# A change to a kernel

A Trainium2 kernel in raw Bass. Each change is traced through the code before it is run; then its result is given, and at the end why.

## The inputs

From the reference program:

~~~python
D_MODEL = 2048
BATCH = 1
SEQ = 256
DEPTH = 1
MEM_LEN = 256
HEAD_DIM = 64
A_WIDTH = 3 * D_MODEL // 8
A_HEADS = A_WIDTH // HEAD_DIM
A_PATTERNS = ((128, 1), (512, 4), (2048, 16))
B_WIDTH = D_MODEL // 4
B_HEADS = B_WIDTH // HEAD_DIM
BLOCK_Q = 128
C_HEADS = 4
C_VW = 3 * D_MODEL // 8
C_DV = C_VW // C_HEADS
C_DK = C_DV // 2
C_KW = C_HEADS * C_DK
C_GATE_RANK = 16
C_GATE_TAU = 16.0
C_CHUNK = 64
MIX_WIDTH = A_WIDTH + B_WIDTH + C_VW
PROJ_SPLITS = (A_WIDTH, A_WIDTH, A_WIDTH, B_WIDTH, B_WIDTH, B_WIDTH, B_HEADS, C_KW, C_KW, C_VW, C_VW, C_GATE_RANK)
PROJ_WIDTH = sum(PROJ_SPLITS)
CROSS_HEADS = 4
CROSS_DH = 128
CROSS_WIDTH = CROSS_HEADS * CROSS_DH
D_FF = ((8 * D_MODEL // 3 + 127) // 128) * 128
CONV_W = 3
REL_BUCKETS = 32
REL_MAX_DIST = 2048
EPS = 1e-6
NSA_HEADS = 8
NSA_KV_GROUPS = 2
NSA_HPG = NSA_HEADS // NSA_KV_GROUPS
NSA_HEAD_DIM = 128
NSA_WIDTH = NSA_HEADS * NSA_HEAD_DIM
NSA_KV_WIDTH = NSA_KV_GROUPS * NSA_HEAD_DIM
CMP_BLOCK = 32
def setup_inputs(seed=0):
    out = dict(first_inputs(seed))
    for name, value in second_inputs(seed + 1).items():
        if name != "x":
            out[name + "_2"] = value
    return out
def setup_inputs(seed=0):
    import zlib
    import numpy as np
    out = dict(_drawn_inputs(seed))
    spreads = {}
    factors = {'mem_norm': 6.445,
     'f_bias': 46.784,
     'c_gate_b': 3.023,
     'norm_cross': 8.0,
     'conv_b': 5.035,
     'ln1_w_2': 4.812,
     'cmp_pe_k_2': 116.183,
     'cmp_pe_v_2': 97.764,
     'gdn_norm_w_2': 22.223,
     'ln2_w_2': 13.176,
     'ln_f_w_2': 21.877,
     'norm_ffn': 3.702,
     'rel_table_2': 10.739,
     'cmp_w1_k_2': 2.686}
    for name, (base, spread) in spreads.items():
        noise = np.random.default_rng([zlib.crc32(name.encode()), seed]).standard_normal(out[name].shape)
        drawn = base * np.exp(spread * noise) if base else spread * noise
        out[name] = jnp.asarray(drawn.astype(out[name].dtype))
    for name, factor in factors.items():
        out[name] = (out[name] * factor).astype(out[name].dtype)
    return out
~~~

## The kernel

This version passes the check below. Parts that the changes do not touch are left out, as marked.

~~~python
import numpy as np
from contextlib import ExitStack
import concourse.bass as bass
from concourse import mybir
F32 = mybir.dt.float32
F32R = mybir.dt.float32r
ACT = mybir.ActivationFunctionType
ALU = mybir.AluOpType
AX = mybir.AxisListType
P = 128
S = 256
TT = S // P
D = 2048
# ... lines 14 to 17 left out
CH = 512
ITEM = 2048
RAW = 4
SPL = 2
ROW = 2048
A_W, A_H, A_D = 768, 12, 64
# ... lines 24 to 26 left out
X_H, X_D = 4, 128
# ... lines 28 to 55 left out
def build(nc, t_in, out):
    ctx = ExitStack()
    with ctx:
        def sb(name, shape, dt=F32, c=ctx):
            return c.enter_context(nc.sbuf_tensor(name, shape, dt))
        def sem(name):
            return ctx.enter_context(nc.semaphore(name))
        pe_, act_, dve_ = nc.tensor, nc.scalar, nc.vector
        ident = sb("ident", [P, P])
        tri = sb("tri", [P, TT, S])
        gains = sb("gains", [P, 6, KD])
        st = sb("st", [P, 128])
        ones = sb("ones", [P, P])
        eps_c = st[:, 127:128]
# ... lines 70 to 83 left out
        raw_ready = [sem(f"raw_ready{i}") for i in range(RAW)]
# ... lines 85 to 88 left out
        evac = [sem("evac0"), sem("evac1")]
        at_end = {k: sem(f"{k}_stage") for k in ("act", "dve")}
        landed = {}
        stages = []
        class Gemm:
# ... lines 94 to 96 left out
            def __init__(self, name, lhs, kt0=0, evac_act=None, evac_dve=None, epi=None):
# ... lines 98 to 106 left out
                self.loop = self.n > 1 and self.ipc % RAW == 0
                self.ea, self.ed, self.epi = evac_act, evac_dve, epi
                self.tiles = range(TT)
                self.after_first = {}
                self.hidden_from = None
                self.needs = None
                self.lhs_from = None
                self.lhs_wait = {}
                self.norm = None
                self.done = 1
                self.ahead_of = {}
# ... lines 118 to 123 stand in the diff
                self.lhs_from, self.norm = stage.lhs_from, stage.norm
                stage.norm.gemm = self
                self.done = 2
            def chunks(self, e, body):
# ... lines 128 to 136 left out
            def load(self, e):
                def body(n, first):
                    for j in range(self.ipc):
                        i = self.b + n * self.ipc + j
                        if not (first and self.b + j < RAW):
                            e.wait_ge(lo_ready, (i - RAW + 1) * 2)
                        elif self.b == 0:
                            x_load(e, j)
                        e.dma_start(w_raw[:, (self.slot(n, j)) % RAW, 0:self.cols(j)],
                                    self.w[bass.ds(n * self.ipc + j, 1), :, 0:self.cols(j)].rearrange(
                                        "a p f -> p (a f)")).then_inc(raw_ready[self.slot(n, j) % RAW], 16)
                self.chunks(e, body)
# ... lines 149 to 157 left out
            def make_hi(self, e, n, j):
                i, s = self.b + n * self.ipc + j, self.slot(n, j)
                e.wait_ge(raw_ready[s % RAW], self.count(n, j) * 16)
                if not (isinstance(n, int) and i < SPL):
                    e.wait_ge(item_done, i - SPL + 1)
                for a, b in self.parts(j):
                    act_.activation(w_hi[:, s % SPL, a:b], w_raw[:, s % RAW, a:b], ACT.Copy).then_inc(hi_ready, 1)
            def make_lo(self, e, n, j):
                i, s = self.b + n * self.ipc + j, self.slot(n, j)
                for p, (a, b) in enumerate(self.parts(j)):
                    e.wait_ge(hi_ready, i * 2 + p + 1)
                    dve_.tensor_tensor(w_lo[:, s % SPL, a:b], w_raw[:, s % RAW, a:b],
                                       w_hi[:, s % SPL, a:b].bitcast(F32), ALU.subtract).then_inc(lo_ready, 1)
            def split(self, e, make, evacuate, epilogue):
                at = Gemm.every.index(self)
                k = "act" if make is Gemm.make_hi else "dve"
                def body(n, first):
                    for j in range(self.ipc):
# ... lines 176 to 181 left out
                        if first and j == 2 and self.norm:
                            if make is Gemm.make_hi:
                                self.norm.root(e, 1)
                            else:
                                self.norm.inverse(e, 1).then_inc(scaled, 1)
# ... lines 187 to 204 left out
            def out_act(self, e, n, tiles=range(TT)):
# ... lines 206 to 208 left out
                if self.both_act and 1 in tiles:
                    e.wait_ge(item_done, self.b + (n + 1) * self.ipc)
                    self.ea(e, n, 1)
            def out_dve(self, e, n, tiles=range(TT)):
                if self.both_act:
                    return
                if not self.ea and 0 in tiles:
                    e.wait_ge(tile0_done, self.c + n + 1)
                    self.ed(e, n, 0)
                if 1 in tiles:
                    e.wait_ge(item_done, self.b + (n + 1) * self.ipc)
                    self.ed(e, n, 1)
            def act(self, e):
# ... lines 222 to 228 stand in the diff
                w = self.width
                s = self.slot(n, j) % SPL
                i = self.b + n * self.ipc + j
                e.wait_ge(lo_ready, i * 2 + 1)
                if first and self.lhs_from is not None:
                    base, kt0 = self.lhs_from
                    pairs = (sum(self.kts[:j + 1]) - kt0 + 1) // 2
                    if pairs > 0:
                        e.wait_ge(turned_lo, base + pairs)
# ... lines 238 to 250 stand in the diff
                        wl = w_lo[:, s, k * w:(k + 1) * w]
                        xh, xl = self.tile(hi, kt, t), self.tile(lo, kt, t)
                        o = acc[t][:, 0:w]
                        pe_.matmul(o, xh, wh, start=kt == 0, stop=False)
                        pe_.matmul(o, xh, wl, start=False, stop=False)
                        mm = pe_.matmul(o, xl, wh, start=False, stop=kt == K - 1)
                    if t == TT - 1:
                        mm.then_inc(item_done, 1)
                    elif j == last:
                        mm.then_inc(tile0_done, 1)
                if j == last and len(self.tiles) == 1:
                    e.sem_inc(tile0_done, 1)
# ... lines 263 to 285 left out
        def rows_to(dst, width=CH, f=ACT.Copy, norm=None):
            def ea(e, n):
                if norm:
                    e.wait_ge(scaled, norm.ready)
                act_.activation(dst[:, 0, bass.ds(n * width, width)], acc[0][:, 0:width], f,
                                scale=norm.inv(0) if norm else 1.0).then_inc(evac[0], 1)
            def ed(e, n, t):
                o = dst[:, t, bass.ds(n * width, width)]
                if norm:
                    dve_.tensor_scalar(o, acc[t][:, 0:width], norm.inv(t), None, ALU.mult).then_inc(evac[t], 1)
                else:
                    dve_.tensor_copy(o, acc[t][:, 0:width]).then_inc(evac[t], 1)
            return ea, ed
        def add_to_x():
            def ed(e, n, t):
                xs = x[:, t, bass.ds(n * CH, CH)]
                dve_.tensor_tensor(xs, acc[t][:], xs, ALU.add).then_inc(evac[t], 1)
            return None, ed
        class Steps:
            def __init__(self, name, pe=None, act=None, dve=None, parts=1, pe_last=None):
                self.name = name
                self.f = {"pe": pe, "act": act, "dve": dve}
                self.parts = parts
                self.pe_last = pe_last
            def walk(self, k, e):
                if self.parts > 1 and self.f[k]:
                    yield from self.f[k](e)
                elif self.parts > 1:
                    for _ in range(self.parts):
                        yield
                elif self.f[k]:
                    self.f[k](e)
                    yield
                else:
                    yield
            def run(self, k, e):
                for _ in self.walk(k, e):
                    pass
        fenced = {k: sem(f"{k}_fence") for k in ("act", "dve")}
        fences = [0]
        class Together:
# ... lines 327 to 347 left out
            def done(self, k, i):
# ... lines 349 to 352 left out
            def wait_done(self, e, k, works):
                last = max(works, key=lambda d: self.through[k][d])
                if self.done(k, last):
                    e.wait_ge(*self.done(k, last))
# ... lines 357 to 372 left out
            def run(self, k, e):
                items = [(g, n, j) for g in self.gemms for n in range(g.n) for j in range(g.ipc)]
                at = Gemm.every.index(self.gemms[-1])
                ahead = items + [(g, 0, 0) for g in Gemm.every[at + 1:at + 2]]
                make = Gemm.make_hi if k == "act" else Gemm.make_lo
                work, done = self.pieces(k, e), 0
# ... lines 379 to 385 stand in the diff
                        if j == 0 and q:
                            (g0, n0, _) = items[q - 1]
                            if not g0.own_out:
                                (g0.out_act if k == "act" else g0.out_dve)(e, n0, (1,) if g0.first_out else (0, 1))
                        if self.gemms[0].done <= q + 1 < len(ahead):
# ... lines 391 to 393 left out
                        if j == g.ipc - 1 and g.first_out and not g.own_out:
                            (g.out_act if k == "act" else g.out_dve)(e, n, (0,))
                    while done < len(slots) and slots[done] <= q:
# ... lines 397 to 407 left out
        def to_lhs(src, n, hi, lo, kt0=0, gain=None):
# ... lines 409 to 421 left out
            def act(e):
                for p in range(n // 2):
# ... lines 424 to 428 left out
                    else:
                        for i in (2 * p, 2 * p + 1):
                            ins = act_.activation(hi[:, kt0 + i, :], b[:, (i % 2) * S:(i % 2 + 1) * S], ACT.Copy,
                                                  scale=gain[:, i:i + 1])
# ... lines 433 to 455 left out
        def to_tiles(pairs, scale=None, banks=None, per=4, ready=None, paired=False):
# ... lines 457 to 475 left out
            def act(e):
                for i, (src, dst) in enumerate(pairs):
# ... lines 478 to 481 left out
                    act_.activation(dst, bank, ACT.Copy,
                                    scale=1.0 if scale is None else scale[i]).then_inc(tr_out, 1)
# ... lines 484 to 490 left out
        squared = sem("squared")
        scaled = sem("scaled")
        norms = [0]
        class Norm:
# ... lines 495 to 498 left out
            def inv(self, t):
                c = 64 + self.base + t
                return st[:, c:c + 1]
            def of(self, src, row):
                self.src, self.row = src, row
            def root(self, e, t):
                act_.activation(self.row(t), self.src[:, t, :], ACT.Square, accum_out=st[:, t:t + 1])
                e.drain()
                act_.activation(st[:, 2 + t:3 + t], st[:, t:t + 1], ACT.Sqrt, scale=1.0 / D,
                                bias=eps_c).then_inc(squared, 1)
            def inverse(self, e, t):
                e.wait_ge(squared, self.base + t + 1)
                return dve_.reciprocal(self.inv(t), st[:, 2 + t:3 + t])
        a_gained, a_summed, a_squares, a_scale = [sem(n) for n in (
            "along_gained", "along_summed", "along_squares", "along_second")]
        alongs = [0, 0, 0]
        class Along:
            def __init__(self, gemm, gain, junk, row=None, turns_=True, hi=h_hi, lo=h_lo, banks=(4, 5), block=None,
                         ready=None):
# ... lines 518 to 534 left out
            def out(self, e, c):
                for t in range(TT):
                    e.wait_ge(evac[t], self.gemm.c + c + 1)
            def squares(self, e, c, at=80):
                if at == 80:
                    self.added(e, c)
                else:
                    e.wait_ge(a_gained, self.gained + c + 1)
                e.drain()
                for t in range(TT):
                    col = at + t * 4 + c
                    ins = act_.activation(self.junk[:, t * CH:(t + 1) * CH], self.block(t, c), ACT.Square,
                                          accum_out=st[:, col:col + 1])
                if self.row is not None and at == 80:
                    ins.then_inc(a_squares, 1)
                elif c == self.blocks - 1:
                    ins.then_inc(a_done, 1)
            def gain_x(self, e, c):
                e.wait_ge(a_squares, self.gained + c + 1)
# ... lines 554 to 557 left out
            def turn(self, e, c, pairs=None):
                if self.row is None:
                    self.added(e, c)
                else:
                    e.wait_ge(a_gained, self.gained + c + 1)
# ... lines 563 to 589 left out
            def summed(self, e, at, to):
                return dve_.tensor_reduce(st[:, to:to + TT], st[:, at:at + TT * 4].rearrange("p (t c) -> p t c", t=TT),
                                          AX.X, ALU.add)
            def root(self, e):
                e.wait_ge(a_summed, self.sums + 1)
                act_.activation(st[:, 98:100], st[:, 96:98], ACT.Sqrt, scale=1.0 / D,
                                bias=eps_c).then_inc(squared, TT)
                if self.row is not None:
                    e.wait_ge(a_scale, self.seconds + 1)
                    act_.activation(st[:, 102:104], st[:, 100:102], ACT.Sqrt, scale=1.0 / D,
                                    bias=eps_c).then_inc(squared, TT)
            def inverse(self, e):
                e.wait_ge(a_done, self.sums + 1)
# ... lines 603 to 605 left out
                ins.then_inc(a_summed, 1)
                one = self.first or self.norm
                e.wait_ge(squared, one.base + TT)
# ... lines 609 to 611 left out
                if self.row is not None:
# ... lines 613 to 615 left out
                    e.sem_inc(a_scale, 1)
                    e.sem_inc(scaled, TT)
                    two = 64 + self.norm.base
                    e.wait_ge(squared, self.norm.base + TT)
# ... lines 620 to 623 left out
                e.sem_inc(scaled, TT)
        a_done = sem("along_squared")
        def norm_to_lhs(name, src, rows, hi, lo, gain, need=None):
# ... lines 627 to 640 left out
            def dve(e):
                td(e)
                norm.gemm.make_lo(e, 0, 1)
                norm.inverse(e, 0).then_inc(scaled, 1)
# ... lines 645 to 657 left out
        class Unit:
            def __init__(self, q, k, v, blocks, scale, bias=None, kw=P, extra=None, gate=None, first=True,
                         last=True, part=(0, P), hi=None, lo=None, row=None):
# ... lines 661 to 669 left out
        def attention(name, units, L, PT, need=None, needs={}, pe_needs={}, v_need=None, scores_first=False):
# ... lines 671 to 740 left out
            def act(e):
                for i in range(N + 4):
# ... lines 743 to 749 left out
                    if i < N:
                        u = units[i]
                        e.wait_ge(s_max, ub + i + 1)
                        for n, (qt, kts, at) in enumerate(u.seg):
                            a = L[:, i % 2, at:at + len(kts) * u.kw]
                            ins = act_.activation(a, a, ACT.Exp, bias=st[:, 16 + 8 * (i % 2) + n:17 + 8 * (i % 2) + n],
                                                  accum_out=st[:, 18 + 8 * (i % 2) + n:19 + 8 * (i % 2) + n])
# ... lines 757 to 821 left out
        def load(e, name, dst, src, after=None, pe_last=None):
            if name not in landed:
                landed[name] = sem("in_" + name)
            if after is not None:
                for k in at_end:
                    e.wait_ge(at_end[k], after)
                e.wait_ge(*pe_last)
            e.dma_start(dst, src).then_inc(landed[name], 16)
        def got(e, name, loads=1):
            if name not in landed:
                landed[name] = sem("in_" + name)
            e.wait_ge(landed[name], 16 * loads)
# ... lines 834 to 836 left out
        def in_blocks(name, src, n, kt0, lhs_of, ready, each=1, banks=None):
            base = turns[0]
            turns[0] += n // 2
            blocks = n // (2 * each)
# ... lines 841 to 917 left out
        la = tt1f[:, 3512:3512 + LAW]
        la_t = tt1f[:, 3512 + LAW:3512 + 2 * LAW]
        SMALL_L = 5
# ... lines 921 to 926 stand in the diff
                load(e, "toe_tables", tadd[i], t_in[f"toe_add{i}"])
            load(e, "small1", w_s1, t_in["w_small1"])
# ... lines 929 to 935 stand in the diff
            e.wait_ge(toe_out, 2)
            for rows, row in ((row1, tsum[0]), (row2, tsum[1])):
                e.dma_start(rows, row).then_inc(toe_dma, 16)
# ... lines 939 to 943 left out
        pool_steps.append(first_pool)
# ... lines 945 to 949 left out
        def toe_dve(e):
            got(e, "toe_tables", 6)
            for i in range(2):
                e.wait_ge(toe_mm, i + 1)
                dve_.tensor_tensor(tsum[i], wk[2 + i][0:(A_H, N_H)[i], 0:TOE], tadd[i], ALU.add).then_inc(toe_out, 1)
# ... lines 955 to 957 left out
        class Mix:
            norm = Norm()
            blocks = D // CH
            base = turns[0]
            turns[0] += KD // 2
            lhs_from = (base, 0)
# ... lines 964 to 976 left out
        def mix_hi(c):
            def f(e):
                for p in (2 * c, 2 * c + 1):
                    e.wait_ge(turned, Mix.base + p + 1)
                    for i in (2 * p, 2 * p + 1):
                        ins = act_.activation(h_hi[:, i, :], wk[p % len(wk)][:, (i % 2) * S:(i % 2 + 1) * S], ACT.Copy,
                                              scale=gains[:, 0, i:i + 1])
# ... lines 984 to 993 left out
                            op1=ALU.subtract)
                    ins.then_inc(turned_lo, 1)
            return f
# ... lines 997 to 1002 stand in the diff
            dve_.memset(eps_c, EPS)
            got(e, "constants", 2)
            for c in range(2):
                mix_lo(c)(e)
# ... lines 1007 to 1012 stand in the diff
        stages.append(Steps("start", start_pe, start_act, start_dve))
        mix = Mix
        lhs = (h_hi, h_lo)
# ... lines 1016 to 1029 left out
        def mix_dve(e):
# ... lines 1031 to 1034 left out
            for t in range(TT):
                mix.norm.inverse(e, t).then_inc(scaled, 1)
            e.drain()
            yield
# ... lines 1039 to 1045 stand in the diff
        s1_la, s1_abs, s1_ln, s1_log, s1_cum, s1_split, s1_cols, s1_colc = [
            sem(n) for n in ("gate_logits", "gate_abs", "gate_ln", "log_gates", "gates_summed", "small1_split",
                             "small1_columns", "small1_copied")]
        s2_split = sem("small2_split")
        QUARTERS = 4
        def small_quarter(out_, w_hi_, w_lo_, c, q):
            for kt in range(q * KD // QUARTERS, (q + 1) * KD // QUARTERS):
                wh, wl = w_hi_[:, kt * c:(kt + 1) * c], w_lo_[:, kt * c:(kt + 1) * c]
                pe_.matmul(out_, wh, h_hi[:, kt, :], start=kt == 0, stop=False)
                pe_.matmul(out_, wl, h_hi[:, kt, :], start=False, stop=False)
                mm = pe_.matmul(out_, wh, h_lo[:, kt, :], start=False, stop=kt == KD - 1)
            return mm
        def small1_pe(e):
            yield
            e.wait_ge(s1_split, 2)
            e.wait_ge(turned_lo, Mix.base + KD // 2)
            for q in range(QUARTERS):
                mm = small_quarter(wk[4][0:24, 0:S], ws1_hi, ws1_lo, 24, q)
                if q == QUARTERS - 1:
# ... lines 1065 to 1071 stand in the diff
            for t in range(TT):
                mm = pe_.matmul(wk[t][:, 0:C_KW], cols1[0:C_R, t * P:(t + 1) * P], w_g2, start=True, stop=True)
            mm.then_inc(s1_la, 1)
            yield
            yield
            yield
# ... lines 1078 to 1083 stand in the diff
                for k in range(t + 1):
                    pe_.matmul(wk[4][:, S + t * 8:S + t * 8 + 8], tri[:, k, t * P:(t + 1) * P], la[:, k * 8:k * 8 + 8],
                               start=k == 0, stop=k == t)
            for h in range(C_H):
                for t in range(TT):
                    c = 16 + t * C_KW + h * C_DK
                    mm = pe_.matmul(wk[(5, 3)[h // 2]][0:C_DK, (h % 2) * S:(h % 2 + 1) * S], la[:, c:c + C_DK],
                                    tri[:, t, :], start=t == 0, stop=t == 1)
            mm.then_inc(s1_cum, 1)
# ... lines 1093 to 1099 stand in the diff
            e.wait_ge(s1_cols, 1)
            act_.activation(cols1, wk[4][0:24, 0:S], ACT.Copy).then_inc(s1_colc, 1)
            yield
            yield
# ... lines 1104 to 1106 left out
            act_.activation(la_t, la_t, ACT.Ln, bias=ones[:, 0:1]).then_inc(s1_ln, 1)
# ... lines 1108 to 1111 left out
            act_.activation(c8[:], wk[4][0:8, 0:S], ACT.Copy, scale=-1.0)
            act_.activation(crow[:], wk[4][:, S:S + 16].rearrange("p (t h) -> p t h", t=TT), ACT.Copy)
            for h in range(0, C_H, 2):
                act_.activation(b_t[:, h:h + 2, :], wk[(5, 3)[h // 2]][0:C_DK, :].rearrange("p (a b) -> p a b", a=2),
                                ACT.Copy, scale=1.0 / 16)
            yield
        def small1_dve(e):
            e.wait_ge(s1_split, 1)
# ... lines 1120 to 1126 stand in the diff
                dve_.scalar_tensor_tensor(out=la[:, t * 8:t * 8 + 8],
                                          in0=wk[4][:, S + t * 24 + C_R:S + (t + 1) * 24], scalar=inv, in1=fb,
                                          op0=ALU.mult, op1=ALU.add)
                dve_.scalar_tensor_tensor(out=la[:, 16 + t * C_KW:16 + (t + 1) * C_KW], in0=wk[t][:, 0:C_KW],
                                          scalar=inv, in1=gb, op0=ALU.mult, op1=ALU.add)
# ... lines 1132 to 1144 left out
        small1 = Steps("small1", small1_pe, small1_act, small1_dve, 7 + QUARTERS, (s1_cum, 1))
# ... lines 1146 to 1249 left out
        def gla_act(e):
# ... lines 1251 to 1253 left out
            def squares(t):
                for h in range(C_H):
                    act_.activation(pt1f[:, 0:C_DV], wk[2 * t + h // 2][:, (h % 2) * C_DV:(h % 2 + 1) * C_DV],
                                    ACT.Square, accum_out=st[:, 32 + t * 4 + h:33 + t * 4 + h])
                    e.drain()
# ... lines 1259 to 1290 left out
            act_.activation(st[:, 40:48], st[:, 32:40], ACT.Sqrt, scale=1.0 / C_DV, bias=eps_c).then_inc(g_ss, 1)
# ... lines 1292 to 1351 left out
        turn_a = Steps("turn_a", *to_tiles(
            [((lambda t, c=P1_QA + i * P: p1[:, t, c:c + P]), tt1[:, i, :]) for i in range(A_H)],
            ready=lambda e, part: chunk_out(e, win, (5, 6, 7)[part])))
        turn_a_base = tr_groups[0]
        turn_b = Steps("turn_b", *to_tiles(
            [((lambda t, c=P1_QB + i * P: p1[:, t, c:c + P]), tt1[:, 12 + i, :]) for i in range(8)],
            scale=[A_D ** -0.5] * 4 + [1.0] * 4, banks=(wk[5],), per=1, ready=lambda e, part: chunk_out(e, win, 9 + part // 4)))
# ... lines 1359 to 1391 left out
        def ac_ed(e, n, t):
# ... lines 1393 to 1395 left out
            dve_.tensor_tensor(o, acc[t][:], o, ALU.add).then_inc(evac[t], 1)
        def b_ed(e, n, t):
            c = slice(n * CH, (n + 1) * CH)
            dve_.tensor_tensor(x[:, t, c], acc[t][:], x2[:, t, c], ALU.add).then_inc(evac[t], 1)
        wout_ac = WoutAC("wout_ac", (g_hi, g_lo), 0, None, ac_ed)
        wout_ac.lhs_wait = {0: lambda e: e.wait_ge(turned_lo, turn_oc.lhs_from[0] + 3),
# ... lines 1402 to 1405 left out
        mem_n = Along(None, gains[:, 1, :], pt1f, banks=(5,),
                      block=lambda t, c: p1[:, t, mem_cols[c]:mem_cols[c] + CH], ready=lambda e, c: got(e, "mem", 4))
        kvr = p1[:, :, 0:1024]
        qr = p1[:, :, 1024:1536]
        junk = tt1f[:, 8 * S:8 * S + TT * CH]
        mem_n.junk = junk
# ... lines 1412 to 1417 left out
        def mem_act(e):
            e.wait_ge(item_done, win.b + win.n * win.ipc)
# ... lines 1420 to 1429 left out
        def mem_dve(e):
            e.wait_ge(item_done, win.b + win.n * win.ipc)
# ... lines 1432 to 1442 left out
        ckv_k.lhs_from = mem_n.lhs_from
        cq = Gemm("cq", (cr_hi, cr_lo), 0, *rows_to(qr, norm=cross.norm))
        cq.lhs_from = cross.lhs_from
# ... lines 1446 to 1454 left out
        def cross_attention():
# ... lines 1456 to 1458 left out
            scale = X_D ** -0.5
# ... lines 1460 to 1504 left out
            def exponents(e, h):
                e.wait_ge(s_max, ub + h + 1)
                for qt in range(TT):
                    c = slice(qt * S, (qt + 1) * S)
                    ins = act_.activation(lx[h % 3][:, c], sc[h][:, c], ACT.Exp, scale=scale,
                                          bias=st[:, col(h, qt):col(h, qt) + 1],
                                          accum_out=st[:, col(h, 2 + qt):col(h, 2 + qt) + 1])
# ... lines 1512 to 1546 left out
            def largest(e, h):
# ... lines 1548 to 1552 left out
                dve_.tensor_scalar(a, a, -scale, FLOOR, ALU.mult, ALU.min).then_inc(s_max, 1)
            def inverse(e, h):
# ... lines 1555 to 1557 left out
                dve_.reciprocal(st[:, col(h, 4):col(h, 6)], st[:, col(h, 2):col(h, 4)]).then_inc(s_sum, 1)
# ... lines 1559 to 1649 left out
        stg_turned, ep_tap, ep_conv, ep_silu, ep_mul, ep_hi, ep_lo = [sem(n) for n in (
# ... lines 1651 to 1664 left out
        class Hidden:
# ... lines 1666 to 1670 left out
            def pe(self, e, n):
# ... lines 1672 to 1677 left out
                for c in range(nt):
                    for t in range(TT):
                        per = self.tiles if self.kind == "conv" else 2
# ... lines 1681 to 1688 left out
            def act(self, e, n, part):
                i, k = self.base + n, self.tiles
                if self.kind == "conv":
                    if part == 0:
                        e.wait_ge(stg_turned, i + 1)
                        for c in range(k):
                            w = self.taps(n, c)
                            ins = act_.activation(cv[:, c, :], wk[1][:, c * S:(c + 1) * S], ACT.Identity,
                                                  scale=w[:, 2:3], bias=w[:, 3:4])
# ... lines 1698 to 1739 left out
        def up(name, kind, kt0, ct0, tiles, f, width=CH, norm=None, first=False):
# ... lines 1741 to 1798 left out
        win2.lhs_from = final.lhs_from
# ... lines 1800 to 2123 left out
        def conv_act(e):
            got(e, "conv2", 3)
            for p in range(CONV + 1):
                for i in (2 * p, 2 * p + 1):
                    if p < CONV:
                        e.wait_ge(v_tr, p + 1)
                        act_.activation(tg[:, i, :], conv_bank(i), ACT.Copy, scale=cw2[:, i, 3:4]).then_inc(v_first, 1)
# ... lines 2131 to 2160 left out
        rows2 = Steps("rows2", *to_tiles([
            ((lambda t, i=i: tg[:, i, t * P:(t + 1) * P]), pg[:, :, i * P:(i + 1) * P]) for i in range(24)],
            banks=bank_halves(wk[2], wk[3], wk[4]), paired=True, ready=lambda e, part: e.wait_ge(v_silu, part + 1)))
# ... lines 2164 to 2169 left out
        def unit_act(e):
            for t in range(TT):
                if t == 0:
                    e.drain()
                act_.activation(wgf[:, t * 2048:(t + 1) * 2048], pg[:, t, 0:2048], ACT.Square).then_inc(n_sq, 1)
                yield
            e.wait_ge(n_rt, 1)
            act_.activation(ssn, ssn, ACT.Sqrt, bias=eps_c).then_inc(n_rt, 1)
# ... lines 2178 to 2208 left out
        def lmask_pool(e):
            for k in ("pe", "act", "dve"):
                e.wait_ge(*second.done(k, W_ROWS))
# ... lines 2212 to 2247 left out
        def delta(b):
# ... lines 2249 to 2295 left out
            def act(e):
                for t in range(TT):
                    for o in range(2):
                        e.wait_ge(d_m, z4 + 2 * t + o + 1)
                        a, own = ((AT[t], ngrow), (LT[t], grow))[o]
                        for j, h in enumerate(hs):
                            ins = act_.activation(a[:, j, :], a[:, j, :], ACT.Exp, scale=1.0 - 2 * o,
                                                  bias=own[:, t * 8 + h:t * 8 + h + 1])
# ... lines 2304 to 2316 left out
            def dve(e):
                for t in range(TT):
                    e.wait_ge(d_e, z2 + t + 1)
                    dve_.tensor_tensor(AT[t], bank4[2 * t], bc(cmt[:, 0, :], 4), ALU.add).then_inc(d_m, 1)
# ... lines 2321 to 2339 left out
                for t in range(TT):
# ... lines 2341 to 2344 left out
                    dve_.tensor_tensor(TR[t], bc(ident[:], 4), TR[t], ALU.subtract).then_inc(d_Tc, 1)
# ... lines 2346 to 2423 left out
        def gate_ea(e, n, t):
            if n >= 2 and t == 0:
                e.wait_ge(gates_out[n % 2], 16 * (n // 2))
            act_.activation(x[:, t, 1024 + (n % 2) * CH:1024 + (n % 2 + 1) * CH], acc[t][:],
                            ACT.Copy, scale=ln1.norm.inv(t)).then_inc(evac[t], 1)
# ... lines 2429 to 2456 left out
        cmp[0].lhs_wait = {0: lambda e: [e.wait_ge(*second.done(k, W_FLAT)) for k in ("act", "dve")]}
        stages.append(second)
        def gates_pool(e):
            for n in range(merge.n):
                for t in range(TT):
                    e.wait_ge(evac[t], merge.c + n + 1)
# ... lines 2463 to 2472 left out
        def gates_back(e):
            for k in at_end:
                e.wait_ge(at_end[k], after_gdn)
            e.wait_ge(*second.done("pe", W_ST1))
# ... lines 2477 to 2481 left out
        o_sq, o_rt = sem("delta_squared"), sem("delta_root")
        sso, rto = sm[:, 336:352], sm[:, 352:368]
        def gnorm_act(e):
            e.wait_ge(*second.done("dve", W_ST1))
            for t in range(TT):
                act_.activation(pg[:, t, 1024:2048], pg[:, t, 2048:3072], ACT.Square).then_inc(o_sq, 1)
            yield
            e.wait_ge(o_rt, 1)
            act_.activation(sso, sso, ACT.Sqrt, scale=1.0 / G_D, bias=eps_c).then_inc(o_rt, 1)
# ... lines 2491 to 2493 left out
        def gnorm_dve(e):
# ... lines 2495 to 2498 left out
            for t in range(TT):
                e.wait_ge(o_sq, t + 1)
# ... lines 2501 to 2523 left out
        def pa_ed(e, n, t):
# ... lines 2525 to 2527 left out
            dve_.tensor_tensor(g, acc[t][:], g, ALU.mult).then_inc(evac[t], 1)
        def pb_ed(e, n, t):
# ... lines 2530 to 2532 left out
            dve_.tensor_tensor(g, acc[t][:], g, ALU.mult).then_inc(evac[t], 1)
            e.drain()
            dve_.tensor_tensor(a, a, g, ALU.add).then_inc(merged, 1)
# ... lines 2536 to 2546 left out
        def merged_to(e, k):
            if k == 8:
                e.wait_ge(item_done, pb.b + pb.n * pb.ipc)
# ... lines 2550 to 2552 left out
        wo.lhs_from = turn_m.lhs_from
# ... lines 2554 to 2579 left out
        def x_back(e):
            e.wait_ge(*together.done("dve", 1))
# ... lines 2582 to 2592 left out
        row_out = sb("row_out", [P, D], F32, arf)
        pool_steps.append(lambda e: load(e, "norm_out", row_out[:], t_in["ln_f"].to_broadcast([P, D]),
                                         after=before_f2 + 1, pe_last=(item_done, up2_a.b + up2_a.n * up2_a.ipc)))
        for half_ in ("a", "b"):
            hidden = up("up2_" + half_, "square", 0, 0, 4, ACT.Relu, norm=ln2, first=half_ == "a")
            down2 = down("down2_" + half_, hidden, 4)
            hidden.hand_epilogue_to(down2)
            if half_ == "a":
# ... lines 2601 to 2613 stand in the diff
            for c in range(last.blocks - 1):
# ... lines 2615 to 2641 stand in the diff
        @block.sync
        def _(e):
            load(e, "constants", ident[:], t_in["ident"])
# ... lines 2645 to 2655 stand in the diff
                f(e)
        def program(e, k):
            for i, s in enumerate(stages):
                s.run(k, e)
                stage_end(e, k, i, s)
        @block.tensor
        def _(e):
            program(e, "pe")
        @block.scalar
# ... lines 2665 to 2669 left out
def layout(i):
# ... lines 2671 to 2674 left out
    def weights(name, w):
        _, n, kts, width = {s[0]: s for s in gemm_specs()}[name]
# ... lines 2677 to 2777 left out
def kernel(**inputs):
# ... lines 2779 to 2782 left out
    t_in = {k: nc.dram_tensor("in_" + k, v.shape, F32, kind="ExternalInput").ap() for k, v in arrays.items()}
# ... lines 2784 to 2787 left out
~~~

## The check

Each version is built for the chip and then run in the instruction-level simulator with its race detector on. The run must end, and the outputs must be finite and agree with the reference within bounds. A version can fail by a data race, a semaphore race, a deadlock, NaN or inf, wrong values, a read of memory that it has not written, or a refusal by the build. The simulator fills memory that was never written with NaN and refuses most reads of bytes that still belong to an earlier tile. The race detector takes semaphore waits and drains, with what follows from them, as order. Queue order serves between TensorE's matmuls and transposes, except in the row-tile case below; on another engine it does not order a compute instruction's write after an earlier compute instruction's read, whatever the distance. It also counts as data races, when nothing orders them, two engines on one PSUM bank and 32-partition quadrant, reads included; two matmuls from different row tiles of one tiling mode into one bank and quadrant; and two Pool instructions in which different Q7 cores both read or both write the same 16 partitions, the cores being counted from each operand's start partition. A wait on an engine's compute instruction covers its earlier compute instructions. Most reads of SBUF or PSUM bytes last written under another tensor's name are refused, padding included.

## Change 1, to the kernel above

~~~diff
--- before.py
+++ after.py
@@ -118,6 +118,8 @@
                 self.behind = {}
                 self.first_out = True
                 self.own_out = False
+                self.begun = False
+                self.by_tile = False
                 self.epi_later = False
                 Gemm.every.append(self)
             def follows(self, stage):
@@ -222,7 +224,8 @@
                 self.split(e, Gemm.make_hi, self.out_act, lambda e, n, part: self.epi.act(e, n, part))
             def dve(self, e):
                 self.split(e, Gemm.make_lo, self.out_dve, lambda e, n, part: self.epi.dve(e, n, part))
-            def pe_item(self, e, n, j, first):
+            def pe_item(self, e, n, j, first, tiles=None):
+                tiles = self.tiles if tiles is None else tiles
                 hi, lo = self.lhs
                 last = self.ipc - 1
                 K = sum(self.kts)
@@ -238,13 +241,13 @@
                 if first and j in self.lhs_wait:
                     self.lhs_wait[j](e)
                 if first and self.hidden_from is not None:
-                    base, tiles = self.hidden_from
-                    e.wait_ge(ep_lo, base - (-sum(self.kts[:j + 1]) // tiles))
-                for t in self.tiles:
+                    base, per = self.hidden_from
+                    e.wait_ge(ep_lo, base - (-sum(self.kts[:j + 1]) // per))
+                for t in tiles:
                     if j == 0 and not (first and self.c == 0):
                         e.wait_ge(evac[t], self.c + n)
                     for k in range(self.kts[j]):
-                        if t == self.tiles[0] and k == -(-self.kts[j] // 2):
+                        if t == tiles[0] and k == -(-self.kts[j] // 2):
                             e.wait_ge(lo_ready, i * 2 + 2)
                         kt = sum(self.kts[:j]) + k
                         wh = w_hi[:, s, k * w:(k + 1) * w]
@@ -379,7 +382,13 @@
                 slots = [q for q, i, p in self.order[k]]
                 for q, (g, n, j) in enumerate(items):
                     if k == "pe":
-                        g.pe_item(e, n, j, n == 0)
+                        if g.by_tile and n == g.n - 1 and j >= g.ipc - SPL:
+                            if j == g.ipc - SPL:
+                                for t in range(TT):
+                                    for jj in range(j, g.ipc):
+                                        g.pe_item(e, n, jj, n == 0, (t,))
+                        else:
+                            g.pe_item(e, n, j, n == 0, (1,) if g.begun and q == 0 else None)
                         if n == 0 and ("pe", j) in g.behind:
                             g.behind["pe", j](e)
                     else:
@@ -921,6 +930,7 @@
         lmask = p1[:, 0, P1_VA:P1_VA + SMALL_L * P].rearrange("p (l i) -> p l i", l=SMALL_L)
         cn = p1[:, 1, P1_VA:P1_VA + C_DV]
         def first_pool(e):
+            e.wait_ge(raw_ready[0], 16)
             for i in range(2):
                 load(e, "toe_tables", tw[i], t_in[f"onehot{i}"])
                 load(e, "toe_tables", trel[i], t_in[f"rel{i}"])
@@ -929,7 +939,8 @@
             load(e, "small1", w_g2, t_in["c_gate_w2"])
             load(e, "small1", gb, t_in["c_gate_b"].to_broadcast([P, C_KW]))
             load(e, "small1", fb, t_in["f_bias"].to_broadcast([P, B_H]))
-            load(e, "small1", tri[:], t_in["tri"])
+            e.wait_ge(raw_ready[1], 16)
+            load(e, "tri", tri[:], t_in["tri"])
             load(e, "gla", lmask, t_in["lmask"][:, 0:SMALL_L, :])
             load(e, "gla", cn, t_in["c_norm"].to_broadcast([P, C_DV]))
             load(e, "gla", cmask[:], t_in["cmask"])
@@ -997,6 +1008,7 @@
         def start_pe(e):
             got(e, "constants", 2)
             mix_turn(0)(e)
+            win.pe_item(e, 0, 0, True, (0,))
             mix_turn(1)(e)
         def start_dve(e):
             dve_.memset(ones[:], 1.0)
@@ -1007,6 +1019,7 @@
                 Gemm.every[0].make_lo(e, 0, c)
         def start_act(e):
             got(e, "constants", 2)
+            act_.activation(st[:, 126:127], ident[:, 0:1], ACT.Copy)
             for c in range(2):
                 mix_hi(c)(e)
                 Gemm.every[0].make_hi(e, 0, c)
@@ -1039,7 +1052,7 @@
         mix_rest = Steps("mix", mix_pe, mix_act, mix_dve, 4, (turned, Mix.base + KD // 2))
         mix.norm.of(x, lambda t: rows0[:, t, :])
         win = Gemm("win", lhs, 0, *rows_to(p1, norm=mix.norm))
-        win.lhs_from, win.done = mix.lhs_from, 2
+        win.lhs_from, win.done, win.begun = mix.lhs_from, 2, True
         def chunk_out(e, g, n):
             for t in range(TT):
                 e.wait_ge(evac[t], g.c + n + 1)
@@ -1065,7 +1078,7 @@
                     mm.then_inc(s1_cols, 1)
                 yield
             e.wait_ge(s1_colc, 1)
-            got(e, "small1", 5)
+            got(e, "small1", 4)
             for t in range(TT):
                 pe_.matmul(wk[4][:, S + t * 24:S + (t + 1) * 24], cols1[:, t * P:(t + 1) * P], ident[0:24, 0:24],
                            start=True, stop=True, is_transpose=True)
@@ -1078,6 +1091,7 @@
             yield
             e.wait_ge(s1_log, 1)
             e.wait_ge(toe_out, 2)
+            got(e, "tri")
             for t in range(TT):
                 pe_.matmul(wk[4][0:8, 0:S], la[:, t * 8:t * 8 + 8], tri[:, t, :], start=t == 0, stop=t == 1)
             for t in range(TT):
@@ -1093,7 +1107,7 @@
             yield
             yield
         def small1_act(e):
-            got(e, "small1", 5)
+            got(e, "small1", 4)
             act_.activation(ws1_hi[:], w_s1, ACT.Copy).then_inc(s1_split, 1)
             for _ in range(1 + QUARTERS):
                 yield
@@ -1120,7 +1134,7 @@
             dve_.tensor_tensor(ws1_lo[:], w_s1, ws1_hi[:].bitcast(F32), ALU.subtract).then_inc(s1_split, 1)
             for _ in range(2 + QUARTERS):
                 yield
-            got(e, "small1", 5)
+            got(e, "small1", 4)
             e.wait_ge(s1_la, 1)
             for t in range(TT):
                 inv = mix.norm.inv(t)
@@ -2601,13 +2615,17 @@
                 up2_a = hidden
                 stages.append(down2)
         last = Along(down2, None, sq[:].rearrange("p a b -> p (a b)"), row_out, turns_=False)
-        y_done = [sem("out_left"), sem("out_right")]
-        LEFT = D - CH
+        down2.by_tile = True
+        left_done, right_done = sem("out_left"), sem("out_right")
+        y_sq, y_sum, y_root, y_inv = [sem("out_" + n) for n in ("squared", "summed", "root", "inverse")]
+        LEFT, BY_ACT = D - CH, D // 2
         def out_act(e):
             for c in range(last.blocks - 1):
                 last.squares(e, c)
                 yield
             act_.activation(st[:, 110:111], eps_c, ACT.Sqrt)
+            yield
+            end_act(e, 0)
             yield
         def out_dve(e):
             got(e, "norm_out")
@@ -2615,27 +2633,32 @@
                 last.gain_x(e, c)
                 yield
             yield
-        stages.append(Together("down2_b+out", [down2], [Steps("out_blocks", None, out_act, out_dve, last.blocks)],
-                               [8, 16, 24, 30]))
-        def end_act(e):
-            last.squares(e, last.blocks - 1)
-            e.wait_ge(a_summed, last.sums + 1)
-            act_.activation(st[:, 98:100], st[:, 96:98], ACT.Sqrt, scale=1.0 / D, bias=eps_c).then_inc(squared, TT)
-            e.wait_ge(scaled, last.first.ready)
-            act_.activation(x[:, 1, 0:LEFT], x[:, 1, 0:LEFT], ACT.Copy, scale=last.first.inv(1)).then_inc(y_done[0], 1)
-        def end_dve(e):
-            e.wait_ge(a_squares, last.gained + last.blocks)
-            last.summed(e, 80, 96).then_inc(a_summed, 1)
-            e.wait_ge(squared, last.first.base + TT)
-            c = 64 + last.first.base
-            dve_.reciprocal(st[:, c:c + TT], st[:, 98:100])
+            end_dve(e, 0)
+            yield
+        def end_act(e, t):
+            c = last.blocks - 1
+            e.wait_ge(evac[t], down2.c + down2.n)
+            act_.activation(last.junk[:, t * CH:(t + 1) * CH], last.block(t, c), ACT.Square,
+                            accum_out=st[:, 80 + t * 4 + c:81 + t * 4 + c]).then_inc(y_sq, 1)
+            e.wait_ge(y_sum, t + 1)
+            act_.activation(st[:, 98 + t:99 + t], st[:, 96 + t:97 + t], ACT.Sqrt, scale=1.0 / D,
+                            bias=eps_c).then_inc(y_root, 1)
+            e.wait_ge(y_inv, t + 1)
+            act_.activation(x[:, t, 0:BY_ACT], x[:, t, 0:BY_ACT], ACT.Copy,
+                            scale=last.first.inv(t)).then_inc(left_done, 1)
+        def end_dve(e, t):
+            e.wait_ge(y_sq, t + 1)
+            dve_.tensor_reduce(st[:, 96 + t:97 + t], st[:, 80 + t * 4:84 + t * 4], AX.X, ALU.add).then_inc(y_sum, 1)
+            e.wait_ge(y_root, t + 1)
+            inv = last.first.inv(t)
+            dve_.reciprocal(inv, st[:, 98 + t:99 + t]).then_inc(y_inv, 1)
             e.drain()
-            e.sem_inc(scaled, TT)
-            dve_.tensor_scalar(x[:, 0, 0:LEFT], x[:, 0, 0:LEFT], last.first.inv(0), None, ALU.mult).then_inc(y_done[0], 1)
-            for t in range(TT):
-                dve_.scalar_tensor_tensor(out=x[:, t, LEFT:D], in0=x[:, t, LEFT:D], scalar=last.first.inv(t),
-                                          in1=row_out[:, LEFT:D], op0=ALU.mult, op1=ALU.mult).then_inc(y_done[1], 1)
-        stages.append(Steps("norm_out", None, end_act, end_dve))
+            dve_.scalar_tensor_tensor(out=x[:, t, LEFT:D], in0=x[:, t, LEFT:D], scalar=inv, in1=row_out[:, LEFT:D],
+                                      op0=ALU.mult, op1=ALU.mult)
+            dve_.tensor_scalar(x[:, t, BY_ACT:LEFT], x[:, t, BY_ACT:LEFT], inv, None, ALU.mult).then_inc(right_done, 1)
+        stages.append(Together("down2_b+out", [down2], [Steps("out_blocks", None, out_act, out_dve, last.blocks + 1)],
+                               [8, 16, 24, 30, 31]))
+        stages.append(Steps("norm_out", None, lambda e: end_act(e, 1), lambda e: end_dve(e, 1)))
         arf.close()
         out_done = sem("out_done")
         block = ctx.enter_context(nc.Block())
@@ -2645,11 +2668,12 @@
             load(e, "constants", gains[:], t_in["gains"])
             for g in Gemm.every:
                 g.load(e)
-            e.wait_ge(y_done[0], TT)
-            e.dma_start(out[:, :, 0:LEFT], x[:, :, 0:LEFT]).then_inc(out_done, 16)
-            e.wait_ge(y_done[1], TT)
-            e.dma_start(out[:, :, LEFT:D], x[:, :, LEFT:D]).then_inc(out_done, 16)
-            e.wait_ge(out_done, 32)
+            for t in range(TT):
+                e.wait_ge(left_done, t + 1)
+                e.dma_start(out[:, t, 0:BY_ACT], x[:, t, 0:BY_ACT]).then_inc(out_done, 16)
+                e.wait_ge(right_done, t + 1)
+                e.dma_start(out[:, t, BY_ACT:D], x[:, t, BY_ACT:D]).then_inc(out_done, 16)
+            e.wait_ge(out_done, 16 * 2 * TT)
         @block.gpsimd
         def _(e):
             for f in pool_steps:
~~~

### Trace

1. The hunks in order.
   - Gemm fields `begun`, `by_tile`: flags only.
   - `pe_item` gains `tiles`, and `hidden_from` unpacks into `per`: PE waits, `acc[0]`, `acc[1]`.
   - `Together.run`: the last two items of a `by_tile` Gemm run tile by tile, and a `begun` Gemm runs only tile 1 of item 0.
   - `first_pool`: waits on `raw_ready[0]` and `raw_ready[1]`, and `tri` gets its own semaphore `in_tri`.
   - `start_pe`: tile 0 of win's item 0. `start_act`: writes `st` column 126.
   - win gets `begun`; `small1` counts go from 5 to 4; small1_pe waits for `tri`.
   - End: `y_done` becomes `left_done`/`right_done`; `y_sq`, `y_sum`, `y_root`, `y_inv` are new; `out_blocks` has a fifth part at slot 31; the norm runs per tile; four output DMAs.

2. `pe_item` default. With `tiles=None` it takes `self.tiles`, so old calls keep their loop. The rename matters: `base, per = self.hidden_from` no longer overwrites the argument. `-sum(...) // per` has the old value.

3. Early item 0. Can `win.pe_item(e, 0, 0, True, (0,))` wait for something behind it on PE? With four k-tiles per item (2048/512), `pairs` is (4 + 1)//2 = 2, so it needs `turned_lo` at base + 2. `mix_lo(0)` gives that from pairs 0 and 1, which `mix_turn(0)` has already issued. `lo_ready` 1 and 2 come from `make_lo(e, 0, 0)`, which follows `mix_lo(0)` on DVE; `make_hi(e, 0, 0)` follows `mix_hi(0)` on ACT. Neither needs `mix_turn(1)`. No cycle.

4. Its counts. For t = 0 and j = 0, which is not last, neither branch increments. At q = 0 the call with `(1,)` runs t = 1 and increments `item_done` once. Total for item 0: one, as before. Slot 0 of `w_hi` is overwritten by item 2, whose `make_hi` waits `item_done` >= 1, after tile 1 has finished. The `acc[0]` group starts at kt = 0, and item 1 continues with `start=False`. The transposes between use `wk[...]` banks; the Trainium skill's PSUM page confines a first matmul's clearing to its own bank, so `acc[0]`'s written bits survive. `self.c == 0` skips the evac wait.

5. Pool waits. Could `raw_ready[0]` >= 16 be met by a different increment? The second load into slot 0 waits `lo_ready` >= (4 - 4 + 1) * 2 = 2, which follows the split of the first load, itself after `raw_ready[0]` 16. So the first 16 comes from one DMA. Slot 1 likewise. Sync issues these loads without any wait on Pool in the printed lines, so Pool is only delayed.

6. Load counts. `small1` now holds `w_s1`, `w_g2`, `gb`, `fb`: four, and all three `got(e, "small1", 4)` agree. Leaving 5 anywhere would hang; the diff changes the PE, ACT and DVE uses. `tri` is first read by the cumulative matmuls in small1_pe, and `got(e, "tri")` stands just before them. Any direct ACT or DVE reader of `tri` lies in left-out lines; one downstream of `s1_cum` would be ordered through PE.

7. `act_.activation(st[:, 126:127], ident[:, 0:1], ACT.Copy)`: `ident` is waited for by `got(e, "constants", 2)`. DVE's memset writes column 127 only. No printed line reads 126, and the operand is a legal SBUF column.

8. `by_tile` on down2_b. The slots 8, 16, 24 suggest n = 4 and ipc = 8, hence 32 items. At q = 30 PE runs tile 0 of items 30 and 31, then tile 1 of both; q = 31 issues nothing. Can both splits be resident? `make_hi` for 31 waits `item_done` >= b + 30, which items 0 to 29 give. SPL = 2 holds items 30 and 31 in separate slots, and no later Gemm overwrites them. `lo_ready` for 31 is made by the ahead step at q = 30, with no wait on item 30. Tile 0 of item 31 increments `tile0_done`; tile 1 increments `item_done` for 30, then 31. Counts hold.

9. Slot 31. `out_act` yields 3 + 1 + 1 = 5 and `out_dve` yields 3 + 1 + 1 = 5, matching `last.blocks + 1` and five slots. On DVE at q = 31, `g.out_dve(e, n, (0,))` comes in the text before `while done < len(slots)`. So DVE adds tile 0 into x and raises `evac[0]` to c + 4, and only then enters `end_dve(e, 0)` and waits `y_sq`. ACT's `end_act(e, 0)` waits that `evac[0]`. This rests on `first_out` and not `own_out`; the defaults are True and False, and lines that might alter them are left out. PE's tile 1 needs neither, and writes another bank than the one DVE reads.

10. Handshake for t = 0. Square gives `y_sq` 1; reduce of columns 80:84 gives `y_sum` 1; Sqrt 96 to 98 gives `y_root` 1; reciprocal gives `y_inv` 1; ACT scales columns 0:1024. For t = 1 the columns are 84:88, 97, 99 and every count is 2. Each semaphore has one producing engine. No cycle.

11. Is the junk overwritten without the `e.drain()` that `squares` had? Before the final tile 0 add, DVE ran `gain_x` for c = 2, waiting `a_squares`; that increment follows ACT's third squares. The wait on the last `evac[0]` therefore carries those writes. Tile 1's junk half is covered too.

12. In-place writes of x. ACT's squares read blocks 0 and 1, DVE's `gain_x` writes them after `a_squares`, and ACT's Copy writes after `y_inv`, on a reciprocal later than those gains. Block 3 is read by Square before `y_sq`; DVE rescales it after. Columns 1024:1536 are written by `gain_x`, then by `tensor_scalar` after `e.drain()`, which also orders `inv`. `row_out` was waited for by `got(e, "norm_out")`. Columns 0:1024, 1024:1536 and 1536:2048 cover D.

13. Columns 96 to 99 served earlier norms. DVE rewrites 96 only after `y_sq`, so ACT's earlier reads are finished; ACT rewrites 98 only after `y_sum`, so DVE's are. The dropped `squared`, `scaled` and `a_summed` increments had their waits removed with them, at the last stage.

14. Output. `right_done` sits on the later of two DVE writes and covers both; `left_done` sits on ACT's Copy. Four DMAs give 64, equal to `16 * 2 * TT`. Five more semaphores are created net; the total cannot be formed.

15. Forecast: a pass. The riskiest new access is the tile 0 finish inside the Together, closed by tile 0's evacuation preceding slot 31's piece, and by `gain_x` waiting `a_squares`. What remains is the hidden `first_out` of down2_b, which could turn slot 31 into a hang.

Verdict before the run: it passes the check (chance of passing: 83 in 100).

### Result

The version passed the check.

## Why change 1 passed

A near version failed with a data race:

~~~text
RaceCondition: Single-core race (core 0)
WRITE(st) without proper synchronization with prior op READ(st) which is DVE instruction #2160, but this WRITE is only synchronized with DVE instructions through #2159.
Prior Instruction I-19416 : DVE TensorReduce wait:S[out_squared]>=1 out=[dt.float32@st_set+96:[[128, 128], [1, 1]]] in=[dt.float32@st_set+80:[[128, 128], [1, 4]]] op=AluOpType.add axis=AxisListType.X  update:S[out_summed]++1
[cut]
~~~

From that version to this one:

~~~diff
--- before.py
+++ after.py
@@ -2618,5 +2618,5 @@
         down2.by_tile = True
         left_done, right_done = sem("out_left"), sem("out_right")
-        o_sq, o_sum, o_root, o_inv = [sem("out_" + n) for n in ("squared", "summed", "root", "inverse")]
+        y_sq, y_sum, y_root, y_inv = [sem("out_" + n) for n in ("squared", "summed", "root", "inverse")]
         LEFT, BY_ACT = D - CH, D // 2
         def out_act(e):
@@ -2640,17 +2640,17 @@
             e.wait_ge(evac[t], down2.c + down2.n)
             act_.activation(last.junk[:, t * CH:(t + 1) * CH], last.block(t, c), ACT.Square,
-                            accum_out=st[:, 80 + t * 4 + c:81 + t * 4 + c]).then_inc(o_sq, 1)
-            e.wait_ge(o_sum, t + 1)
+                            accum_out=st[:, 80 + t * 4 + c:81 + t * 4 + c]).then_inc(y_sq, 1)
+            e.wait_ge(y_sum, t + 1)
             act_.activation(st[:, 98 + t:99 + t], st[:, 96 + t:97 + t], ACT.Sqrt, scale=1.0 / D,
-                            bias=eps_c).then_inc(o_root, 1)
-            e.wait_ge(o_inv, t + 1)
+                            bias=eps_c).then_inc(y_root, 1)
+            e.wait_ge(y_inv, t + 1)
             act_.activation(x[:, t, 0:BY_ACT], x[:, t, 0:BY_ACT], ACT.Copy,
                             scale=last.first.inv(t)).then_inc(left_done, 1)
         def end_dve(e, t):
-            e.wait_ge(o_sq, t + 1)
-            dve_.tensor_reduce(st[:, 96 + t:97 + t], st[:, 80 + t * 4:84 + t * 4], AX.X, ALU.add).then_inc(o_sum, 1)
-            e.wait_ge(o_root, t + 1)
+            e.wait_ge(y_sq, t + 1)
+            dve_.tensor_reduce(st[:, 96 + t:97 + t], st[:, 80 + t * 4:84 + t * 4], AX.X, ALU.add).then_inc(y_sum, 1)
+            e.wait_ge(y_root, t + 1)
             inv = last.first.inv(t)
-            dve_.reciprocal(inv, st[:, 98 + t:99 + t]).then_inc(o_inv, 1)
+            dve_.reciprocal(inv, st[:, 98 + t:99 + t]).then_inc(y_inv, 1)
             e.drain()
             dve_.scalar_tensor_tensor(out=x[:, t, LEFT:D], in0=x[:, t, LEFT:D], scalar=inv, in1=row_out[:, LEFT:D],
~~~

The place most easily broken is the first handshake of the new finish. `end_dve` may read `st` columns 80 to 83 only after ACT's Square has written column 83, and the only order is `e.wait_ge(y_sq, t + 1)`. That holds because nothing else increments `y_sq`.

The near version called this semaphore `o_sq`. In the same `build` function stands `o_sq, o_rt = sem("delta_squared"), sem("delta_root")`, and `gnorm_act` increments `o_sq` once per tile. Python closures look the name up when called, and the stages run in `program`, after the rebinding. So `gnorm_act` had already raised `out_squared` to 2, and the waits for 1 and 2 could pass without the final Squares.

The message shows this: the TensorReduce with `wait:S[out_squared]>=1` reads `st_set+80`, and a WRITE of `st` is ordered only through DVE instruction #2159, one before it. The writer is cut off. It is likely ACT's Square through `accum_out`, which waits only for tile 0's `evac`, raised before the reduce.

The new names leave `o_sq` bound to `delta_squared`. The deciding rule, late binding, is Python's, and the bindings it acts on are in the printed code; that semaphore waits give order comes from the stated check.

On a chip. No chip run of this version is shown, and a pass in the simulator leaves that open.

The trace in hindsight. The forecast was right. Steps 9 to 13 decided it: tile 0's evacuation precedes the slot 31 piece, and the Square, reduce, Sqrt, reciprocal chain counts 1 then 2. Step 10's "Each semaphore has one producing engine" is true here, but the names were never tested against earlier bindings in `build`, which is where the near version broke. Steps 6, 8 and 9 leaned partly on left-out lines: other readers of `tri`, the ahead step, and `first_out` of `down2`. The pass settles those three doubts for the simulator, and the semaphore total of step 14 as well.

To carry over. When a change adds semaphores to one long builder function whose nested functions run later, search for every earlier binding of each new name, because a reused name redirects old increments to the new semaphore.
